# A change to a kernel

A Trainium2 kernel in raw Bass. Each change is traced through the code before it is run; then its result is given, and at the end why.

## The inputs

From the reference program:

~~~python
D_MODEL = 1024
BATCH = 1
SEQ = 2048
DEPTH = 1
DEC_BATCH = 8
DEC_SEQ = 16
PAST_LEN = 1024
CHUNK = 64
WINDOW = 128
WINDOW_CHUNKS = WINDOW // CHUNK
HEAD_DIM = 64
N_Q_HEADS = 8
N_KV_HEADS = 2
GROUP = N_Q_HEADS // N_KV_HEADS
ATTN_WIDTH = N_Q_HEADS * HEAD_DIM
KV_WIDTH = N_KV_HEADS * HEAD_DIM
CONV_CH = 512
CONV_K = 31
FFN_K = 3
D_FF = 2816
N_BUCKETS = 32
MAX_DISTANCE = 128
RMS_EPS = 1e-6
LN_EPS = 1e-5
NEG = -1e30
IN_SIZES = (ATTN_WIDTH, KV_WIDTH, KV_WIDTH, CONV_CH, CONV_CH, D_MODEL, D_MODEL)
IN_WIDTH = sum(IN_SIZES)
IN_SPLITS = tuple(int(s) for s in np.cumsum(IN_SIZES)[:-1])
kernel_name = "hybrid_swa_conformer_convffn_stream_step"
_drawn_inputs = setup_inputs
def setup_inputs(seed: int = 0) -> dict:
    key = jax.random.key(seed)
    ks = iter(jax.random.split(key, 40))
    f32 = jnp.float32
    def nrm(shape, scale):
        return jax.random.normal(next(ks), shape, f32) * scale
    def gain(shape):
        return 1.0 + nrm(shape, 0.05)
    L = DEPTH
    return {
        "x_prompt": nrm((BATCH, SEQ, D_MODEL), 1.0),
        "x_sample": nrm((DEC_BATCH, DEC_SEQ, D_MODEL), 1.0),
        "cache_k": nrm((L, DEC_BATCH, WINDOW, N_KV_HEADS, HEAD_DIM), 1.0),
        "cache_v": nrm((L, DEC_BATCH, WINDOW, N_KV_HEADS, HEAD_DIM), 1.0),
        "cache_conv": nrm((L, DEC_BATCH, CONV_K - 1, CONV_CH), 0.5),
        "cache_ffn": nrm((L, DEC_BATCH, FFN_K - 1, D_FF), 1.0),
        "c_prompt": nrm((BATCH, D_MODEL), 1.0),
        "c_sample": nrm((DEC_BATCH, D_MODEL), 1.0),
        "rel_table": nrm((N_BUCKETS, N_Q_HEADS), 0.5),
        "w_ada": nrm((L, D_MODEL, 6 * D_MODEL), 0.5 * D_MODEL ** -0.5),
        "b_ada": nrm((L, 6 * D_MODEL), 0.02),
        "g_pre_mix": gain((L, D_MODEL)),
        "g_post_mix": gain((L, D_MODEL)),
        "g_pre_ffn": gain((L, D_MODEL)),
        "g_post_ffn": gain((L, D_MODEL)),
        "w_in": nrm((L, D_MODEL, IN_WIDTH), D_MODEL ** -0.5),
        "sinks": nrm((L, N_Q_HEADS), 1.0),
        "w_o_attn": nrm((L, ATTN_WIDTH, D_MODEL), ATTN_WIDTH ** -0.5),
        "conv_w": nrm((L, CONV_K, CONV_CH), CONV_K ** -0.5),
        "conv_b": nrm((L, CONV_CH), 0.02),
        "ln_g": gain((L, CONV_CH)),
        "ln_b": nrm((L, CONV_CH), 0.02),
        "w_pw": nrm((L, CONV_CH, D_MODEL), CONV_CH ** -0.5),
        "w_out": nrm((L, D_MODEL, D_MODEL), D_MODEL ** -0.5),
        "w_gate": nrm((L, D_MODEL, D_FF), D_MODEL ** -0.5),
        "w_up": nrm((L, D_MODEL, D_FF), D_MODEL ** -0.5),
        "ffn_conv_w": nrm((L, FFN_K, D_FF), FFN_K ** -0.5),
        "ffn_conv_b": nrm((L, D_FF), 0.02),
        "w_down": nrm((L, D_FF, D_MODEL), D_FF ** -0.5),
    }
def setup_inputs(seed=0):
    import zlib
    import numpy as np
    out = dict(_drawn_inputs(seed))
    spreads = {}
    factors = {'g_post_mix': 3.793,
     'g_post_ffn': 4.095,
     'sinks': 8.0,
     'conv_b': 5.339,
     'ln_g': 3.453,
     'ln_b': 8.0,
     'ffn_conv_b': 8.0}
    for name, (base, spread) in spreads.items():
        noise = np.random.default_rng([zlib.crc32(name.encode()), seed]).standard_normal(out[name].shape)
        drawn = base * np.exp(spread * noise) if base else spread * noise
        out[name] = __import__('jax').numpy.asarray(drawn.astype(out[name].dtype))
    for name, factor in factors.items():
        out[name] = (out[name] * factor).astype(out[name].dtype)
    return out
~~~

## The kernel

This version passes the check below. Parts that the changes do not touch are left out, as marked.

~~~python
from contextlib import ExitStack, contextmanager
import numpy as np
import concourse.bass as bass
from concourse import mybir
ALU = mybir.AluOpType
ACT = mybir.ActivationFunctionType
AX = mybir.AxisListType
F32 = mybir.dt.float32
F16 = mybir.dt.float16
P = 128
D = 1024
KD = D // P
CHUNK = 64
HD = 64
CT = 4
TAPS = 31
FT = 22
FTAPS = 3
STREAMS = 8
SQ = 16
SKEYS = CHUNK + SQ
NVEC = 1 + STREAMS
# ... lines 23 to 25 left out
WSCALE = 64.0
UNSCALE = 1.0 / WSCALE
PROMPT = (704, 704, 640)
SAMPLE = (0, 0, STREAMS * SQ)
BLOCK = (352, 352, 384)
GROUPS = 3
T = 768
# ... lines 33 to 36 left out
U_IN, U_MIX, U_OUT, U_UP, U_DOWN, UNITS = 0, 30, 38, 46, 90, 106
KMAX = 11
T_IN, T_MIX, T_OUT, T_UP, T_DOWN, TILES = 0, 30, 46, 54, 98, 106
S_IN, S_MIX, S_OUT, S_UP, S_DOWN, STEPS = 0, 30, 46, 54, 98, 114
# ... lines 41 to 51 left out
SUM = events("pre", "mean", "var", "post", "ffn", "end")
# ... lines 53 to 55 left out
def steps_done(g, step, b=1):
    return 2 * (g * STEPS + step) + b + 1
def read_done(g, tile, parity, b):
    return g * TILES + tile + b + 1 - parity
def pieces(g, b):
    lo, hi = b * BLOCK[g], (b + 1) * BLOCK[g]
    if SAMPLE[g] and b == 1:
        return [(lo, PROMPT[g] - lo, False), (PROMPT[g], SAMPLE[g], True)]
    return [(lo, hi - lo, False)]
def streaming_layer(nc, x, w8, w11, w_ada, b_ada, cond, gains, rel, onehot, headmask, identity, sinks, sinks_s,
# ... lines 66 to 68 left out
    with ExitStack() as ctx:
# ... lines 70 to 73 left out
        def sem(name):
            return ctx.enter_context(nc.semaphore(name))
        main = bank("main", [P, 4, 512])
        ps_score = bank("ps_score", [P, 2, 512])
        ps_av = bank("ps_av", [P, 512])
        ps_pt = bank("ps_pt", [P, 512])
# ... lines 80 to 82 left out
        shared = sb("shared", [P, 18432])
        gates = shared[:, 0:16 * T].rearrange("p (m t) -> p m t", m=16)
        q = shared[:, 16 * T:20 * T].rearrange("p (m t) -> p m t", m=4)
        att = shared[:, 20 * T:24 * T].bitcast(F16).rearrange("p (s m t) -> p s m t", s=2, m=4)
# ... lines 87 to 90 left out
        dw = xres_words[:, 0:CT * T].rearrange("p (c t) -> p c t", c=CT)
# ... lines 92 to 101 left out
        yc = yc_words[:, :].bitcast(F16).rearrange("p (s c t) -> p s c t", s=2, c=CT)
# ... lines 103 to 106 left out
        kk = sb("kk", [P, CHUNK + T])
        vv = sb("vv", [P, CHUNK + T])
        glu = sb("glu", [P, CT, TAPS - 1 + 704])
        glu_s = sb("glu_s", [P, CT, STREAMS, TAPS - 1 + SQ])
        ks = sb("ks", [P, STREAMS, SKEYS])
        vw = sb("vw", [P, STREAMS, SKEYS])
# ... lines 113 to 115 left out
        newt, acc, acc_next = (small[:, n, :] for n in (0, 2, 4))
# ... lines 117 to 125 left out
        ident = sb("ident", [P, P])
        ones = sb("ones", [P, P])
        silu_c = sb("silu_c", [P, KD, NVEC])
# ... lines 129 to 143 left out
        cond_sb = shared[:, 0:KD * NVEC].rearrange("p (k n) -> p k n", k=KD)
        tanh_c = shared[:, 256:256 + KD * NVEC].rearrange("p (k n) -> p k n", k=KD)
# ... lines 146 to 151 stand in the diff
        first_in = sem("first_in")
        consts_in = sem("consts_in")
        x_in = [sem(f"x_in{b}") for b in range(2)]
        ada_in = [sem(f"ada_in{s}") for s in range(4)]
        w_in = [sem(f"w_in{s}") for s in range(2)]
        stored = sem("stored")
        w_hi = sem("w_hi")
        w_lo = sem("w_lo")
# ... lines 160 to 165 stand in the diff
        sq_ready = sem("sq_ready")
        out_sq = sem("out_sq")
# ... lines 168 to 171 left out
        ss_acc = sem("ss_acc")
        ss_mm = sem("ss_mm")
# ... lines 174 to 193 left out
        centred = sem("centred")
# ... lines 195 to 198 left out
        yc_ready = sem("yc_ready")
# ... lines 200 to 207 left out
        dve_conv = sem("dve_conv")
        act_own = sem("act_own")
        block = ctx.enter_context(nc.Block())
        class Own:
# ... lines 212 to 218 left out
            def link(self, ins):
                self.mark(ins)
                self.wait()
            @contextmanager
            def loop(self, lo, hi, steps):
                at = self.n
                with self.eng.Fori(lo, hi) as i:
                    self.extra = (i - lo) * steps
                    yield i
                assert self.n - at == steps, (self.n - at, steps)
                self.extra = 0
                self.n = at + steps * (hi - lo)
        firsts = [(cond_sb, cond), (rel_sb, rel), (oh_sb, onehot), (ident[:, :], identity)]
        consts = [(gain_sb[:, :, :], gains), (bada_sb[:, :], b_ada), (mask_sb[:, :], headmask), (sink_sb[:, :], sinks),
                  (sink_s_sb[:, :], sinks_s), (convw_sb[:, :, :], conv_w), (convb_sb[:, :], conv_b),
                  (lng_sb[:, :], ln_g), (lnb_sb[:, :], ln_b), (fw_sb[:, :, :], fconv_w), (fb_sb[:, :], fconv_b),
                  (ks[:, :, 0:CHUNK], k_hist), (vw[:, :, 0:CHUNK], v_hist),
                  (ffn_hist_sb[:, :, :, :], ffn_hist)] + [
                  (glu_s[:, c, :, 0:TAPS - 1], conv_hist[:, c, :, :]) for c in range(CT)]
        CONSTS = 16 * len(consts)
# ... lines 239 to 245 stand in the diff
            sp.dma_start(y[:, :, START[g] + c0:START[g] + c1], xres[:, :, c0:c1]).then_inc(stored, 16)
        def apply_steps(g, index):
# ... lines 248 to 252 left out
        def paired(g, step, unit, b):
            return steps_done(g, step - 1) + 2 * b + unit + 1
# ... lines 255 to 257 left out
        def _(sp):
            for dst, src in firsts:
                sp.dma_start(dst, src).then_inc(first_in, 16)
            def load_x(g, b, again=False):
                c = slice(b * BLOCK[g], (b + 1) * BLOCK[g])
                src = x[:, :, START[g] + c.start:START[g] + c.stop]
                dst = xres[:, :, c] if again else scratch[b][:, :, 0:BLOCK[g]]
                sp.dma_start(dst, src).then_inc(x_in[b], 16)
# ... lines 266 to 270 left out
            for dst, src in consts:
                sp.dma_start(dst, src).then_inc(consts_in, 16)
            for n in range(ADA_PAIRS):
                if n >= 4:
                    sp.wait_ge(ada_mm, n - 3)
                sp.dma_start(ada_raw[:, 2 * (n % 4):2 * (n % 4) + 2, :, :],
                             w_ada[2 * n:2 * n + 2, :, :, :].rearrange("u p k n -> p u k n"))\
                  .then_inc(ada_in[n % 4], 16)
# ... lines 279 to 286 stand in the diff
                        sp.wait_ge(ada_mm, ADA_PAIRS + 4 * (i - LATE_PAIR - 1) + s + 1)
                    sp.dma_start(ada_late[s], w_ada[bass.ds(2 * KD + 4 * (i - LATE_PAIR) + s, 1), :, :, :]
                                 .rearrange("u p k n -> p (u k) n")).then_inc(ada_in[s], 16)
            for g in range(GROUPS):
                if g > 0:
                    for s in range(2):
                        sp.wait_ge(w_lo, g * UNITS + s - 1)
                        unit8(s, s)
                    sp.wait_ge(mm, 2 * g * STEPS)
# ... lines 296 to 299 left out
                def units8(lo, hi, late=False):
                    with sp.Fori(lo, hi) as i:
# ... lines 302 to 309 stand in the diff
                        sp.wait_ge(att_ready, ITEM0[g + 1])
                        for b in range(2):
# ... lines 312 to 318 stand in the diff
                        units8(lo, hi)
                for lo, hi in ((0, 2), (2, KD)):
                    if lo > 0 and g < GROUPS - 1:
                        sp.wait_ge(gelu_ready, 2 * (g + 1) * FT)
                        load_x(g + 1, 0)
                    with sp.Fori(lo, hi) as i:
                        for s in range(2):
                            sp.wait_ge(w_lo, g * UNITS + U_DOWN + 2 * i + s - 1)
# ... lines 327 to 329 left out
            for b in range(2):
                sp.wait_ge(y_ready, 2 * (GROUPS - 1) + b + 1)
# ... lines 332 to 357 left out
        def _(pe):
            def split_product(out, s, kw, nk, moving, k0, cols, start, stop, parts=None):
# ... lines 360 to 369 left out
            def column_sums(g, kind, b):
                B = BLOCK[g]
                pe.wait_ge(ss_acc, ACC[kind, g, b])
                pe.matmul(ps_score[:, b, 0:B], ones[:, :], acc[:, b * B:(b + 1) * B], start=True, stop=True)\
                  .then_inc(ss_mm, 1)
            def token_sums(g, kind, b):
                B, Q = BLOCK[g], BLOCK[g] // 4
# ... lines 377 to 386 left out
            def spread(g, kind, b):
                Q = BLOCK[g] // 4
# ... lines 389 to 393 left out
            def psum_free(g, tile, b, parity):
                if isinstance(tile, int) and g * TILES + tile < 2:
                    return
                pe.wait_ge(free[parity], read_done(g, tile - 2, parity, b))
            def plain(g, unit, tile, parity, b):
                pe.wait_ge(w_lo, g * UNITS + unit + 1)
                psum_free(g, tile, b, parity)
                cols = slice(b * BLOCK[g], (b + 1) * BLOCK[g])
                split_product(main[:, 2 * parity + b, 0:BLOCK[g]], parity, 0, KD, hm, 0, cols,
                              True, True).then_inc(mm, 1)
# ... lines 404 to 415 left out
            def item_transpose(g, n):
                pe.wait_ge(probs, ITEM0[g] + n + 1)
                for r in range(4):
                    ins = pe.transpose(ps_pt[:, P * r:P * r + P], prob[:, P * r:P * r + P], ident[:, :])
                ins.then_inc(pt_ready, 1)
            def item_output(g, n):
                pe.wait_ge(pt_copied, ITEM0[g] + n + 1)
                for j in range(2):
                    ins = pe.matmul(ps_av[64 * j:64 * j + 64, P:P + 256], vtok[:, 64 * j:64 * j + 64],
                                    pt[:, 256 * j:256 * j + 256], start=True, stop=True)
                ins.then_inc(av_ready, 1)
            def sample_scores(g, n):
                item = ITEM0[g] + n
# ... lines 429 to 436 left out
            def sample_transpose(g, n):
                pe.wait_ge(probs, ITEM0[g] + n + 1)
                for s in range(4):
                    ins = pe.transpose(ps_pt[0:SKEYS, P * s:P * s + P], prob[:, SKEYS * s:SKEYS * s + SKEYS],
                                       ident[:, :])
                ins.then_inc(pt_ready, 1)
            def sample_output(g, n):
# ... lines 444 to 463 left out
                token_sums(0, "pre", b)
                spread(0, "pre", b)
# ... lines 466 to 498 stand in the diff
                for unit in range(2):
                    plain(g, unit, unit, unit, 0)
                if g > 0:
                    token_sums(g, "pre", 1)
                    spread(g, "pre", 1)
# ... lines 504 to 543 stand in the diff
                                  w_out_parts[:, slot]).then_inc(mm, 1)
                pe.wait_ge(mg_lo, g * 2 * KD + 2 * KD - 1)
                for n in range(2):
                    pe.wait_ge(w_lo, g * UNITS + U_OUT + n + 1)
                    out_pass(0, n, n, w_out_slot(n), 0)
                with pe.Fori(1, 4) as i:
                    for s in range(2):
                        pe.wait_ge(w_lo, g * UNITS + U_OUT + 2 * i + s + 1)
# ... lines 552 to 598 left out
        def _(act):
            own = Own(act, act_own)
            def high(g, unit, s, nk, steps, n=None):
                act.wait_ge(w_in[s], 8 * (g * UNITS + unit - s) + 16)
                if steps is not None:
                    act.wait_ge(mm, steps)
                dst = whl[:, s, 0, 0:nk, :] if n is None else w_out_parts[:, w_out_slot(n), 0]
                act.activation(dst, raw[:, s, 0:nk, :], ACT.Copy, scale=WSCALE)
                act.activation(raw[:, s, 0:nk, :], raw[:, s, 0:nk, :], ACT.Copy, scale=WSCALE).then_inc(w_hi, 1)
            def tile_read(g, step, b):
                act.wait_ge(mm, steps_done(g, step, b))
            def blk(g, b):
                return slice(b * BLOCK[g], (b + 1) * BLOCK[g])
# ... lines 612 to 617 left out
            def high_of_h(g, b, index, steps):
                for k in steps:
                    act.wait_ge(xa_ready, apply_base(g, index) + k + 1)
                    c0, w, _ = pieces(g, b)[-1 if k == KD else 0]
                    at = c0 - b * BLOCK[g]
# ... lines 623 to 632 left out
            def stage_prompt(g, n):
                item = ITEM0[g] + n
# ... lines 635 to 639 left out
            def exp_item(g, n, width):
                act.wait_ge(shifted, ITEM0[g] + n + 1)
                act.activation(esink[:, :], esink[:, :], ACT.Exp)
                act.activation(prob[:, 0:width], prob[:, 0:width], ACT.Exp).then_inc(exped, 1)
            def copy_prompt(g, n):
                act.wait_ge(pt_ready, ITEM0[g] + n + 1)
                act.activation(vtok[:, 0:P], ps_av[:, 0:P], ACT.Copy)
                act.activation(pt, ps_pt[:, :], ACT.Copy).then_inc(pt_copied, 1)
            def stage_sample(g, n):
# ... lines 649 to 651 left out
                for j in range(2):
                    for m in range(4):
                        ins = act.activation(
                            qz[64 * j:64 * j + 64, :, :].rearrange("p s (t h) -> p s t h", h=8)[:, :, :, 4 * j + m],
                            q[64 * j:64 * j + 64, m, c0:c0 + 4 * SQ].rearrange("p (s t) -> p s t", s=4), ACT.Copy)
                ins.then_inc(staged, 1)
            def copy_sample(g, n):
                act.wait_ge(pt_ready, ITEM0[g] + n + 1)
# ... lines 660 to 669 stand in the diff
                tile_read(g, step, b)
# ... lines 671 to 697 stand in the diff
            for g in range(GROUPS):
                B = BLOCK[g]
                if g == 0:
                    for b in range(2):
                        act.wait_ge(x_in[b], 16)
                        square(scratch[b][:, :, 0:B], squares_first[b][:, :, 0:B])
# ... lines 704 to 709 stand in the diff
                    square(scratch[1][:, :, 0:B], squares_later[:, :, 0:B])
                    act.wait_ge(y_ready, 2 * g)
                    all_high_of_h(g, 0, 0)
# ... lines 713 to 761 stand in the diff
                for b in range(2):
                    sqrt_of(g, "var", b)
                for b in range(2):
                    act.wait_ge(ln_ready, 2 * g + b + 1)
                    for c in range(CT):
                        ins = act.activation(dw[:, c, blk(g, b)], dw[:, c, blk(g, b)], ACT.Identity,
                                             scale=lng_sb[:, c:c + 1], bias=lnb_sb[:, c:c + 1])
                    own.link(ins)
                    act.activation(q[:, :, blk(g, b)], dw[:, :, blk(g, b)], ACT.Tanh).then_inc(silu_ready, 1)
                for b in range(2):
                    act.wait_ge(swish_ready, 2 * g + b + 1)
                    act.activation(yc[:, 0, :, blk(g, b)], dw[:, :, blk(g, b)], ACT.Copy).then_inc(yc_hi, 1)
                def mix(m, s, last=False):
                    high(g, U_MIX + m + 1, 1 - s, KD, steps_done(g, S_MIX + 2 * m - 1), 0 if last else None)
                    for b in range(2):
                        act.wait_ge(mg_ready, 2 * (g * KD + m) + b + 1)
                        act.activation(hm[:, 0, bass.ds(m, 1), blk(g, b)].rearrange("p o t -> p (o t)"),
                                       small[:, 2, blk(g, b)], ACT.Copy, scale=0.5 * UNSCALE).then_inc(mg_hi, 1)
# ... lines 780 to 913 left out
        def _(dve):
            own = Own(dve, dve_own)
            def blk(g, b):
                return slice(b * BLOCK[g], (b + 1) * BLOCK[g])
# ... lines 918 to 956 left out
            def feature_sum(dst, src):
                return dve.tensor_reduce(dst, src.rearrange("p k t -> p t k"), AX.X, ALU.add)
            def reciprocal_root(g, kind, b, scale, eps):
                Q = BLOCK[g] // 4
# ... lines 961 to 976 left out
            def over_tiles(a, n):
                return a.unsqueeze(1).broadcast_to([P, n, a.shape[1]])
# ... lines 979 to 1072 left out
            def sample_logits(g, n):
                dve.wait_ge(scores, ITEM0[g] + n + 1)
                own.link(dve.tensor_tensor(prob[:, 0:4 * SKEYS].rearrange("p (s w) -> p s w", s=4),
                                           ps_score[:, 0, 0:4 * SKEYS].rearrange("p (s w) -> p s w", s=4),
                                           over_tiles(bias_s[:, :], 4), ALU.add))
                shift_rows(SKEYS, sink_s_sb[:, 0:1].broadcast_to([P, 4]))
# ... lines 1079 to 1088 left out
            def normalise(g, n, keys):
                dve.wait_ge(exped, ITEM0[g] + n + 1)
                own.link(dve.tensor_reduce(rowsum[:, :], rows(keys), AX.X, ALU.add))
                own.link(dve.tensor_tensor(rowsum[:, :], rowsum[:, :], esink[:, :], ALU.add))
                own.link(dve.reciprocal(rowsum[:, :], rowsum[:, :]))
                dve.tensor_tensor(rows(keys), rows(keys), over_keys(rowsum[:, :], keys), ALU.mult).then_inc(probs, 1)
            def attention_out(g, n):
                dve.wait_ge(av_ready, ITEM0[g] + n + 1)
                src = ps_av[:, P:P + 256].rearrange("p (m t) -> p m t", m=4)
                cols = bass.ds(n * CHUNK, CHUNK)
                own.link(dve.tensor_copy(att[:, 0, :, cols], src))
                dve.tensor_tensor(att[:, 1, :, cols], src, att[:, 0, :, cols], ALU.subtract).then_inc(att_ready, 1)
            def sample_out(g, n):
# ... lines 1102 to 1104 left out
                hi, lo = (att[:, part, :, c0:c0 + 4 * SQ].rearrange("p m (s t) -> p m s t", s=4) for part in (0, 1))
                for m in range(4):
                    own.mark(dve.tensor_copy(hi[:, m], src[:, m]))
                own.wait()
# ... lines 1109 to 1121 stand in the diff
                    if sample:
                        out = glu_s[:, bass.ds(c, 1), :, TAPS - 1:TAPS - 1 + SQ].rearrange("p o s t -> p (o s) t")
                        value, gate = (a.rearrange("p (s t) -> p s t", t=SQ) for a in (value, gate))
# ... lines 1125 to 1127 left out
                ins.then_inc(free[1], 1)
# ... lines 1129 to 1132 left out
            def conv_taps(g, c, taps, count):
                parts = conv_parts(g)
                for j in taps:
                    for n, (c0, w, sample) in enumerate(parts):
# ... lines 1137 to 1145 left out
                        else:
                            dve.wait_ge(dve_conv, count + len(parts) * (j - 1) + n + 1)
                            ins = dve.scalar_tensor_tensor(out=out, in0=src, scalar=tap, in1=out,
                                                           op0=ALU.mult, op1=ALU.add)
                        ins.then_inc(dve_conv, 1)
            conv_done = [0]
            for g in range(GROUPS):
                B = BLOCK[g]
                if g == 0:
                    for b in range(2):
# ... lines 1156 to 1163 stand in the diff
                    for k in range(KD):
                        low_of_h(g, 0, 0, k)
                    reciprocal_root(g, "pre", 1, 1.0 / D, RMS_EPS)
# ... lines 1167 to 1169 left out
                if SAMPLE[g]:
                    dve.memset(qz, 0.0).then_inc(qz_cleared, 1)
# ... lines 1172 to 1222 stand in the diff
                    reciprocal_root(g, "var", b, 1.0 / (CT * P), LN_EPS)
                    dve.tensor_tensor(dw[:, :, blk(g, b)], dw[:, :, blk(g, b)], over_tiles(rstd(g, "var", b), CT),
                                      ALU.mult).then_inc(ln_ready, 1)
# ... lines 1226 to 1230 left out
                for b in range(2):
                    dve.wait_ge(yc_hi, 2 * g + b + 1)
                    dve.tensor_tensor(yc[:, 1, :, blk(g, b)], dw[:, :, blk(g, b)], yc[:, 0, :, blk(g, b)],
                                      ALU.subtract).then_inc(yc_ready, 1)
# ... lines 1235 to 1374 left out
def kernel(**inputs):
# ... lines 1376 to 1382 left out
    def tiles(w):
        return w.reshape(w.shape[0] // P, P, w.shape[1] // P, P).transpose(2, 1, 0, 3)
    w_in = a["w_in"][0]
    pairs = np.arange(512).reshape(2, 4, HD).transpose(1, 0, 2).reshape(-1)
    wq, wk, wv, wa, wb, wga, wgb = np.split(w_in, np.cumsum([512, 128, 128, 512, 512, 1024]), axis=1)
# ... lines 1388 to 1394 stand in the diff
    for j in range(4):
        rel4[j, :, j] = a["rel_table"]
    c_all = np.concatenate([a["c_prompt"], a["c_sample"]], axis=0)
# ... lines 1398 to 1401 left out
    ins = {
# ... lines 1403 to 1411 left out
        "headmask": np.tile(np.eye(8, dtype=np.float32), (SQ, 1)),
        "identity": np.eye(P, dtype=np.float32),
        "sinks": sink_rows,
        "sinks_s": np.tile(sinks, SQ)[:, None],
# ... lines 1416 to 1448 left out
        return np.concatenate([old, new.transpose(1, 2, 0)], axis=1).reshape(1, STREAMS, 128, 2, HD)
# ... lines 1450 to 1457 left out
~~~

## The check

Each version is built for the chip and then run in the instruction-level simulator with its race detector on. The run must end, and the outputs must be finite and agree with the reference within bounds. A version can fail by a data race, a semaphore race, a deadlock, NaN or inf, wrong values, a read of memory that it has not written, or a refusal by the build. The simulator fills memory that was never written with NaN and refuses most reads of bytes that still belong to an earlier tile. The race detector takes semaphore waits and drains, with what follows from them, as order. Queue order serves between TensorE's matmuls and transposes, except in the row-tile case below; on another engine it does not order a compute instruction's write after an earlier compute instruction's read, whatever the distance. It also counts as data races, when nothing orders them, two engines on one PSUM bank and 32-partition quadrant, reads included; two matmuls from different row tiles of one tiling mode into one bank and quadrant; and two Pool instructions in which different Q7 cores both read or both write the same 16 partitions, the cores being counted from each operand's start partition. A wait on an engine's compute instruction covers its earlier compute instructions. Most reads of SBUF or PSUM bytes last written under another tensor's name are refused, padding included.

## Change 1, to the kernel above

~~~diff
--- before.py
+++ after.py
@@ -146,6 +146,7 @@
         oh_sb = shared[:, 512:512 + 8 * 191].rearrange("p (x r) -> p x r", r=8)
         rel_sb = shared[:, 384:416]
         bias_prod = shared[:, 2304:2304 + SKEYS * 8].rearrange("p (w h) -> p w h", h=8)
+        ada_rows = shared[0:NVEC, 12288:12288 + 2 * D]
         ada_raw = shared[:, 4096:4096 + 8 * KD * P].rearrange("p (s k n) -> p s k n", s=8, k=KD)
         ada_late = [yc_words[:, n * KD * P:(n + 1) * KD * P].rearrange("p (k n) -> p k n", k=KD) for n in range(3)] + [
             small[:, 3:5, :].rearrange("p a t -> p (a t)")[:, 0:KD * P].rearrange("p (k n) -> p k n", k=KD)]
@@ -160,6 +161,8 @@
         mm = sem("mm")
         free = [sem(f"free{p}") for p in range(2)]
         ada_mm = sem("ada_mm")
+        ada_copied = sem("ada_copied")
+        ada_turned = sem("ada_turned")
         bias_mm = sem("bias_mm")
         cond_tanh = sem("cond_tanh")
         cond_ready = sem("cond_ready")
@@ -239,7 +242,7 @@
         FIRSTS = 16 * len(firsts)
         ADA_PAIRS = 2 * KD // 2
         ADA_LATE = 4 * KD
-        LATE_PAIR = 5
+        LATE_PAIR = 1
         OUTPUTS = 6 + 10
         def store_y(sp, g, b):
             c0, c1 = b * BLOCK[g], (b + 1) * BLOCK[g]
@@ -279,8 +282,8 @@
                 if n == 3:
                     for s in range(2):
                         unit8(s, s)
-            def late_units(i):
-                for s in range(4):
+            def late_units(i, slots):
+                for s in slots:
                     if isinstance(i, int):
                         sp.wait_ge(h_ready, 2)
                     else:
@@ -302,8 +305,8 @@
                         for s in range(2):
                             sp.wait_ge(w_lo, g * UNITS + 2 * i + s - 1)
                             unit8(2 * i + s, s)
-                        if late:
-                            late_units(i)
+                            if late:
+                                late_units(i, (2 * s, 2 * s + 1))
                 for lo, hi in ((1, U_OUT // 2), (U_OUT // 2, U_DOWN // 2)):
                     if lo > 1:
                         sp.wait_ge(yc_ready, 2 * g + 2)
@@ -312,7 +315,7 @@
                             load_x(g, b, again=True)
                     if g == 0 and lo == 1:
                         units8(lo, LATE_PAIR + 1)
-                        late_units(LATE_PAIR)
+                        late_units(LATE_PAIR, range(4))
                         units8(LATE_PAIR + 1, LATE_PAIR + ADA_LATE // 4, True)
                         units8(LATE_PAIR + ADA_LATE // 4, hi)
                     else:
@@ -466,33 +469,40 @@
             pe.wait_ge(cond_ready, 1)
             for n in range(ADA_PAIRS):
                 pe.wait_ge(ada_in[n % 4], 16 * (n // 4) + 16)
-                for u in range(2):
-                    for k in range(KD):
-                        ins = pe.matmul(ps_pt[:, NVEC * (2 * n + u):NVEC * (2 * n + u + 1)],
-                                        ada_raw[:, 2 * (n % 4) + u, k, :], silu_c[:, k, :],
-                                        start=(k == 0), stop=(k == KD - 1))
+                if n >= 2:
+                    pe.wait_ge(ada_copied, n - 1)
+                out = (ps_av, ps_pt)[n % 2][0:NVEC, 0:2 * P].rearrange("p (u n) -> p u n", u=2)
+                for k in range(KD):
+                    ins = pe.matmul(out, silu_c[:, k, :], ada_raw[:, 2 * (n % 4):2 * (n % 4) + 2, k, :],
+                                    start=(k == 0), stop=(k == KD - 1))
                 ins.then_inc(ada_mm, 1)
-            def late_products(i, half):
-                for s in range(4):
-                    pe.wait_ge(ada_in[s], 16 * (i - LATE_PAIR + 1 + ADA_PAIRS // 4))
-                    for k in range(KD):
-                        ins = pe.matmul(ps_score[:, half, bass.ds(256 + NVEC * (4 * (i - LATE_PAIR - 4 * half) + s),
-                                                                  NVEC)],
-                                        ada_late[s][:, k, :], silu_c[:, k, :], start=(k == 0), stop=(k == KD - 1))
-                    ins.then_inc(ada_mm, 1)
+            pe.wait_ge(ada_copied, ADA_PAIRS)
+            for u in range(2 * KD):
+                ins = pe.transpose(ps_pt[:, 256 + NVEC * u:256 + NVEC * u + NVEC], ada_rows[:, P * u:P * u + P],
+                                   ident[0:NVEC, 0:NVEC])
+            ins.then_inc(ada_turned, 1)
+            def late_product(i, half, s):
+                pe.wait_ge(ada_in[s], 16 * (i - LATE_PAIR + 1 + ADA_PAIRS // 4))
+                at = 256 + NVEC * (4 * (i - LATE_PAIR - 4 * half) + s)
+                for k in range(KD):
+                    ins = pe.matmul(ps_score[:, half, bass.ds(at, NVEC)],
+                                    ada_late[s][:, k, :], silu_c[:, k, :], start=(k == 0), stop=(k == KD - 1))
+                ins.then_inc(ada_mm, 1)
             PROMPT_ITEM = (item_scores, item_transpose, item_output)
-            SAMPLE_ITEM = (sample_scores, sample_transpose, sample_output)
-            def pair(g, n, item, kinds):
+            def pair(g, n, kinds=None, late=None):
+                def between(slot, part):
+                    if kinds and part is not None:
+                        kinds[part](g, n - 4)
+                    if late is not None:
+                        late_product(n, late, slot)
                 plain(g, 2 * n, 2 * n, 0, 0)
-                if kinds:
-                    kinds[0](g, item)
+                between(0, 0)
                 plain(g, 2 * n, 2 * n, 0, 1)
+                between(1, None)
                 plain(g, 2 * n + 1, 2 * n + 1, 1, 0)
-                if kinds:
-                    kinds[1](g, item)
+                between(2, 1)
                 plain(g, 2 * n + 1, 2 * n + 1, 1, 1)
-                if kinds:
-                    kinds[2](g, item)
+                between(3, 2)
             for g in range(GROUPS):
                 B = BLOCK[g]
                 pe.wait_ge(h_ready, 4 * g + 1)
@@ -504,40 +514,53 @@
                 pe.wait_ge(h_ready, 4 * g + 2)
                 for unit in range(2):
                     plain(g, unit, unit, unit, 1)
-                with pe.Fori(1, 3) as i:
-                    pair(g, i, None, None)
+                late = 0 if g == 0 else None
+                with pe.Fori(1, 4) as i:
+                    pair(g, i, late=late)
+                pair(g, 4, PROMPT_ITEM, late=late)
                 if g == 0:
-                    for i in range(3, LATE_PAIR):
-                        pair(g, i, i - 3, PROMPT_ITEM)
-                    for half in range(2):
-                        with pe.Fori(LATE_PAIR + 4 * half, LATE_PAIR + 4 * half + 4) as i:
-                            pair(g, i, i - 3, PROMPT_ITEM)
-                            late_products(i, half)
+                    with pe.Fori(5, 9) as i:
+                        pair(g, i, PROMPT_ITEM, late=1)
+                with pe.Fori(9 if g == 0 else 5, 14) as i:
+                    pair(g, i, PROMPT_ITEM)
+                plain(g, 28, 28, 0, 0)
+                if g < GROUPS - 1:
+                    item_scores(g, 10)
+                    plain(g, 28, 28, 0, 1)
+                    plain(g, 29, 29, 1, 0)
+                    item_transpose(g, 10)
+                    for b in range(2):
+                        column_sums(g, "mean", b)
+                    plain(g, 29, 29, 1, 1)
+                    item_output(g, 10)
                 else:
-                    with pe.Fori(3, 13) as i:
-                        pair(g, i, i - 3, PROMPT_ITEM)
-                if g < GROUPS - 1:
-                    pair(g, 13, 10, PROMPT_ITEM)
-                    pair(g, 14, None, None)
-                else:
-                    pair(g, 13, 10, SAMPLE_ITEM)
-                    pair(g, 14, 11, SAMPLE_ITEM)
-                for b in range(2):
-                    column_sums(g, "mean", b)
+                    sample_scores(g, 10)
+                    plain(g, 28, 28, 0, 1)
+                    sample_transpose(g, 10)
+                    plain(g, 29, 29, 1, 0)
+                    sample_output(g, 10)
+                    sample_scores(g, 11)
+                    plain(g, 29, 29, 1, 1)
+                    sample_transpose(g, 11)
+                    sample_output(g, 11)
+                    for b in range(2):
+                        column_sums(g, "mean", b)
                 for b in range(2):
                     token_sums(g, "var", b)
                     spread(g, "var", b)
+                def mix(m, s):
+                    pe.wait_ge(w_lo, g * UNITS + U_MIX + m + 1)
+                    for half, src in ((0, att), (1, yc)):
+                        if half == 1:
+                            pe.wait_ge(yc_ready, 2 * g + 2)
+                        for b in range(2):
+                            psum_free(g, T_MIX + 2 * m + half, b, half)
+                            split_product(main[:, 2 * half + b, 0:B], s, 4 * half, 4, src, 0,
+                                          slice(b * B, (b + 1) * B), True, True).then_inc(mm, 1)
                 pe.wait_ge(att_ready, ITEM0[g + 1])
-                pe.wait_ge(yc_ready, 2 * g + 2)
                 with pe.Fori(0, 4) as i:
                     for s in range(2):
-                        m = 2 * i + s
-                        pe.wait_ge(w_lo, g * UNITS + U_MIX + m + 1)
-                        for half, src in ((0, att), (1, yc)):
-                            for b in range(2):
-                                psum_free(g, T_MIX + 2 * m + half, b, half)
-                                split_product(main[:, 2 * half + b, 0:B], s, 4 * half, 4, src, 0,
-                                              slice(b * B, (b + 1) * B), True, True).then_inc(mm, 1)
+                        mix(2 * i + s, s)
                 def out_pass(b, n, s, slot, first):
                     pe.wait_ge(free[s], g * TILES + T_OUT + KD // 2 * b + first)
                     split_product(main[:, 2 * s + b, 0:B], s, 0, KD, hm, 0, slice(b * B, (b + 1) * B), True, True,
@@ -660,10 +683,12 @@
                 act.activation(vtok_s[0:SKEYS, :], ps_score[0:SKEYS, 1, :], ACT.Copy)
                 act.activation(pt[0:SKEYS, :], ps_pt[0:SKEYS, :], ACT.Copy).then_inc(pt_copied, 1)
             PROMPT_ITEM = (stage_prompt, lambda g, n: exp_item(g, n, 512), copy_prompt)
-            SAMPLE_ITEM = (stage_sample, lambda g, n: exp_item(g, n, 4 * SKEYS), copy_sample)
             def glu_tanh(g, step, b):
-                tile_read(g, step, b)
-                act.wait_ge(free[1], read_done(g, step - 1, 1, b))
+                if isinstance(step, int) and step == 0:
+                    act.wait_ge(mm, paired(g, S_IN, 0, b))
+                else:
+                    tile_read(g, step, b)
+                    act.wait_ge(free[1], read_done(g, step - 1, 1, b))
                 act.activation(small[:, 0, blk(g, b)], main[:, b, 0:BLOCK[g]], ACT.Tanh, scale=0.5 * UNSCALE)\
                    .then_inc(free[0], 1)
             def gate_tanh(g, step, parity, b):
@@ -671,27 +696,40 @@
                 act.activation(gates[:, bass.ds(step - 14, 1), blk(g, b)].rearrange("p o t -> p (o t)"),
                                main[:, 2 * parity + b, 0:BLOCK[g]], ACT.Tanh, scale=0.5 * UNSCALE)\
                    .then_inc(free[parity], 1)
-            def pair(g, n, item, kinds, what):
+            def q_tile(g, step, parity, b):
+                read_out(g, step, parity, b, q[:, step - 2, blk(g, b)], UNSCALE * HD ** -0.5).then_inc(free[parity], 1)
+            def kv_tile(g, step, parity, b):
+                dst, dst_s = ((kk, ks), (vv, vw))[parity]
+                if b == 0 and g > 0:
+                    own.link(act.activation(dst[:, 0:CHUNK], dst[:, PROMPT[g - 1]:PROMPT[g - 1] + CHUNK], ACT.Copy))
+                tile_read(g, step, b)
+                for c0, w, sample in pieces(g, b):
+                    at = c0 - b * BLOCK[g]
+                    src = main[:, 2 * parity + b, at:at + w]
+                    if sample:
+                        ins = act.activation(dst_s[:, :, CHUNK:SKEYS],
+                                             src.rearrange("p (s t) -> p s t", t=SQ), ACT.Copy, scale=UNSCALE)
+                    else:
+                        ins = act.activation(dst[:, CHUNK + c0:CHUNK + c0 + w], src, ACT.Copy, scale=UNSCALE)
+                ins.then_inc(free[parity], 1)
+            def pair(g, n, tile, kinds=None):
+                item = n - 4
                 if kinds:
                     kinds[0](g, item)
                 high(g, 2 * n + 1, 1, KD, steps_done(g, 2 * n - 1))
-                if what == "glu":
-                    glu_tanh(g, 2 * n, 0)
-                else:
-                    gate_tanh(g, 2 * n, 0, 0)
+                tile(g, 2 * n, 0, 0)
                 if kinds:
                     kinds[1](g, item)
-                if what == "glu":
-                    glu_tanh(g, 2 * n, 1)
-                else:
-                    gate_tanh(g, 2 * n, 0, 1)
+                tile(g, 2 * n, 0, 1)
                 high(g, 2 * n + 2, 0, KD, steps_done(g, 2 * n))
-                if what != "glu":
-                    gate_tanh(g, 2 * n + 1, 1, 0)
+                if tile is not glu_gate:
+                    tile(g, 2 * n + 1, 1, 0)
                 if kinds:
                     kinds[2](g, item)
-                if what != "glu":
-                    gate_tanh(g, 2 * n + 1, 1, 1)
+                if tile is not glu_gate:
+                    tile(g, 2 * n + 1, 1, 1)
+            def glu_gate(g, step, parity, b):
+                glu_tanh(g, step, b)
             def read_out(g, step, parity, b, dst, scale):
                 tile_read(g, step, b)
                 return act.activation(dst, main[:, 2 * parity + b, 0:BLOCK[g]], ACT.Copy, scale=scale)
@@ -704,6 +742,10 @@
                         sqrt_of(g, "pre", b)
                     high(0, 0, 0, KD, None)
                     high(0, 1, 1, KD, None)
+                    for n in range(ADA_PAIRS):
+                        act.wait_ge(ada_mm, n + 1)
+                        act.activation(ada_rows[:, 2 * P * n:2 * P * n + 2 * P],
+                                       (ps_av, ps_pt)[n % 2][0:NVEC, 0:2 * P], ACT.Copy).then_inc(ada_copied, 1)
                     all_high_of_h(g, 0, 0)
                 else:
                     act.wait_ge(x_in[1], 16 * (2 * g + 1))
@@ -713,49 +755,35 @@
                     sqrt_of(g, "pre", 1)
                 all_high_of_h(g, 1, 1)
                 for b in range(2):
-                    for m in range(2):
-                        act.wait_ge(mm, paired(g, S_IN, m, b))
-                        act.activation(q[:, m, blk(g, b)], main[:, 2 * m + b, 0:B], ACT.Copy,
-                                       scale=UNSCALE * HD ** -0.5).then_inc(free[m], 1)
-                        if b == 1:
-                            high(g, m + 2, m, KD, paired(g, S_IN, m, 1))
-                for m in range(2, 4):
-                    if m == 3:
-                        high(g, m + 1, 0, KD, steps_done(g, m - 1))
-                    for b in range(2):
-                        read_out(g, m, m - 2, b, q[:, m, blk(g, b)], UNSCALE * HD ** -0.5).then_inc(free[m - 2], 1)
-                for p, dst, dst_s in ((0, kk, ks), (1, vv, vw)):
-                    m = 4 + p
-                    high(g, m + 1, (m + 1) % 2, KD, steps_done(g, m - 1))
-                    if g > 0:
-                        own.link(act.activation(dst[:, 0:CHUNK], dst[:, PROMPT[g - 1]:PROMPT[g - 1] + CHUNK], ACT.Copy))
-                    for b in range(2):
-                        tile_read(g, m, b)
-                        for c0, w, sample in pieces(g, b):
-                            at = c0 - b * B
-                            src = main[:, 2 * p + b, at:at + w]
-                            if sample:
-                                ins = act.activation(dst_s[:, :, CHUNK:SKEYS],
-                                                     src.rearrange("p (s t) -> p s t", t=SQ), ACT.Copy, scale=UNSCALE)
-                            else:
-                                ins = act.activation(dst[:, CHUNK + c0:CHUNK + c0 + w], src, ACT.Copy, scale=UNSCALE)
-                        ins.then_inc(free[p], 1)
+                    glu_tanh(g, 0, b)
+                high(g, 2, 0, KD, paired(g, S_IN, 0, 1))
+                for n in range(1, 3):
+                    pair(g, n, q_tile)
+                pair(g, 3, kv_tile)
                 if g > 0:
                     act.wait_ge(stored, 16 * 2 * g)
                 for p in range(2):
-                    act.wait_ge(free[p], g * TILES + 6)
-                if g == 0:
-                    pair(g, 3, 0, PROMPT_ITEM, "glu")
-                with own.loop(4 if g == 0 else 3, 7, 0) as i:
-                    pair(g, i, i - 3, PROMPT_ITEM, "glu")
-                with own.loop(7, 13, 0) as i:
-                    pair(g, i, i - 3, PROMPT_ITEM, "gates")
+                    act.wait_ge(free[p], g * TILES + 8)
+                pair(g, 4, glu_gate, PROMPT_ITEM)
+                with own.loop(5, 7, 0) as i:
+                    pair(g, i, glu_gate, PROMPT_ITEM)
+                with own.loop(7, 14, 0) as i:
+                    pair(g, i, gate_tanh, PROMPT_ITEM)
                 if g < GROUPS - 1:
-                    pair(g, 13, 10, PROMPT_ITEM, "gates")
-                    pair(g, 14, None, None, "gates")
+                    pair(g, 14, gate_tanh, PROMPT_ITEM)
                 else:
-                    pair(g, 13, 10, SAMPLE_ITEM, "gates")
-                    pair(g, 14, 11, SAMPLE_ITEM, "gates")
+                    stage_sample(g, 10)
+                    high(g, 29, 1, KD, steps_done(g, 27))
+                    gate_tanh(g, 28, 0, 0)
+                    exp_item(g, 10, 4 * SKEYS)
+                    gate_tanh(g, 28, 0, 1)
+                    copy_sample(g, 10)
+                    high(g, 30, 0, KD, steps_done(g, 28))
+                    gate_tanh(g, 29, 1, 0)
+                    stage_sample(g, 11)
+                    exp_item(g, 11, 4 * SKEYS)
+                    gate_tanh(g, 29, 1, 1)
+                    copy_sample(g, 11)
                 for b in range(2):
                     act.wait_ge(centred, 2 * g + b + 1)
                     square(dw[:, :, blk(g, b)], q[:, :, blk(g, b)])
@@ -1109,13 +1137,14 @@
                 for m in range(4):
                     ins = dve.tensor_tensor(lo[:, m], src[:, m], hi[:, m], ALU.subtract)
                 ins.then_inc(att_ready, 1)
-            PROMPT_ITEM = (logits, lambda g, n: normalise(g, n, P), attention_out)
-            SAMPLE_ITEM = (sample_logits, lambda g, n: normalise(g, n, SKEYS), sample_out)
+            def glu_pass(c):
+                return 0 if isinstance(c, int) and c == 0 else 6 + 2 * c
             def glu_tile(g, c, b):
+                step = glu_pass(c)
                 th = small[:, 0, blk(g, b)]
-                dve.wait_ge(free[0], read_done(g, 6 + 2 * c, 0, b))
+                dve.wait_ge(free[0], read_done(g, step, 0, b))
                 own.link(dve.tensor_scalar(th, th, 0.5 * UNSCALE, 0.5 * UNSCALE, ALU.mult, ALU.add))
-                dve.wait_ge(mm, steps_done(g, 7 + 2 * c, b))
+                dve.wait_ge(mm, steps_done(g, step + 1, b))
                 for c0, w, sample in pieces(g, b):
                     at = c0 - b * BLOCK[g]
                     value, gate = main[:, 2 + b, at:at + w], small[:, 0, c0:c0 + w]
@@ -1156,8 +1185,8 @@
                         square_sum(g, "pre", b, squares_first[b][:, :, 0:B])
                         reciprocal_root(g, "pre", b, 1.0 / D, RMS_EPS)
                     bias_tables()
-                    dve.wait_ge(ada_mm, ADA_PAIRS)
-                    coefficients(ps_pt[:, 0:2 * KD * NVEC], 0)
+                    dve.wait_ge(ada_turned, 1)
+                    coefficients(ps_pt[:, 256:256 + 2 * KD * NVEC], 0)
                     modulated(g, 0, 0, scratch[0], rstd(g, "pre", 0))
                 else:
                     square_sum(g, "pre", 1, squares_later[:, :, 0:B])
@@ -1172,51 +1201,65 @@
                 if g > 0:
                     own.link(dve.tensor_copy(glu[:, :, 0:TAPS - 1],
                                              glu[:, :, PROMPT[g - 1]:PROMPT[g - 1] + TAPS - 1]))
-                def glu_pair(c, first_chunk=False):
-                    logits(g, c, first_chunk)
-                    normalise(g, c, P)
-                    for b in range(2):
-                        glu_tile(g, c, b)
-                    attention_out(g, c)
-                if g == 0:
-                    glu_pair(0, True)
-                with own.loop(1 if g == 0 else 0, CT, 10) as c:
-                    glu_pair(c)
-                dve.wait_ge(free[1], read_done(g, 13, 1, 1))
+                for b in range(2):
+                    glu_tile(g, 0, b)
                 per_tile = TAPS * len(conv_parts(g))
-                def gate_pair(c, half, item, kinds):
-                    count = conv_done[0] + c * per_tile
-                    taps = (range(0, 16), range(16, TAPS))[half]
-                    if kinds:
-                        kinds[0](g, item)
-                    conv_taps(g, c, taps[:8], count)
-                    if kinds:
-                        kinds[1](g, item)
-                    conv_taps(g, c, taps[8:], count)
-                    if kinds:
-                        kinds[2](g, item)
-                with own.loop(0, 3, 16) as c:
-                    gate_pair(c, 0, 2 * c + 4, PROMPT_ITEM)
-                    gate_pair(c, 1, 2 * c + 5, PROMPT_ITEM)
-                if g < GROUPS - 1:
-                    gate_pair(3, 0, 10, PROMPT_ITEM)
-                    gate_pair(3, 1, None, None)
-                else:
-                    gate_pair(3, 0, 10, SAMPLE_ITEM)
-                    gate_pair(3, 1, 11, SAMPLE_ITEM)
+                def taps(c, lo, hi):
+                    conv_taps(g, c, range(lo, hi), conv_done[0] + c * per_tile)
+                def glu_whole(c):
+                    dve.wait_ge(free[1], read_done(g, glu_pass(c) + 1, 1, 1))
+                glu_whole(0)
+                taps(0, 0, TAPS)
+                def item_pair(item, c, lo, hi, glu_c=None):
+                    logits(g, item, g == 0 and isinstance(item, int) and item == 0)
+                    mid = (lo + hi) // 2
+                    taps(c, lo, mid)
+                    normalise(g, item, P)
+                    if glu_c is not None:
+                        glu_tile(g, glu_c, 0)
+                    taps(c, mid, hi)
+                    attention_out(g, item)
+                    if glu_c is not None:
+                        glu_tile(g, glu_c, 1)
+                THIRDS = (0, 11, 21, TAPS)
+                item_pair(0, 0, 0, 0, 1)
+                glu_whole(1)
+                item_pair(1, 1, THIRDS[0], THIRDS[1], 2)
+                item_pair(2, 1, THIRDS[1], THIRDS[2], 3)
+                item_pair(3, 1, THIRDS[2], THIRDS[3])
+                glu_whole(3)
+                with own.loop(2, CT, 24) as c:
+                    for third in range(3):
+                        item_pair(3 * c - 2 + third, c, THIRDS[third], THIRDS[third + 1])
                 conv_done[0] += CT * per_tile
-                dve.wait_ge(dve_conv, conv_done[0])
                 if g == 0:
                     dve.wait_ge(ada_mm, ADA_PAIRS + ADA_LATE)
                     for half in range(2):
                         coefficients(ps_score[:, half, 256:256 + 2 * KD * NVEC], 2 + 2 * half)
-                for b in range(2):
-                    feature_sum(acc[:, blk(g, b)], dw[:, :, blk(g, b)]).then_inc(ss_acc, 1)
-                for b in range(2):
-                    dve.wait_ge(ss_mm, SUM["mean", g, b])
-                    own.link(dve.tensor_scalar(newt[:, blk(g, b)], ps_score[:, b, 0:B], 1.0 / (CT * P), None, ALU.mult))
-                    dve.tensor_tensor(dw[:, :, blk(g, b)], dw[:, :, blk(g, b)], over_tiles(newt[:, blk(g, b)], CT),
-                                      ALU.subtract).then_inc(centred, 1)
+                def channel_sums():
+                    dve.wait_ge(dve_conv, conv_done[0])
+                    for b in range(2):
+                        feature_sum(acc[:, blk(g, b)], dw[:, :, blk(g, b)]).then_inc(ss_acc, 1)
+                def centre():
+                    for b in range(2):
+                        dve.wait_ge(ss_mm, SUM["mean", g, b])
+                        own.link(dve.tensor_scalar(newt[:, blk(g, b)], ps_score[:, b, 0:B], 1.0 / (CT * P), None,
+                                                   ALU.mult))
+                        dve.tensor_tensor(dw[:, :, blk(g, b)], dw[:, :, blk(g, b)],
+                                          over_tiles(newt[:, blk(g, b)], CT), ALU.subtract).then_inc(centred, 1)
+                if g < GROUPS - 1:
+                    logits(g, 10)
+                    channel_sums()
+                    normalise(g, 10, P)
+                    centre()
+                    attention_out(g, 10)
+                else:
+                    for item in (10, 11):
+                        sample_logits(g, item)
+                        normalise(g, item, SKEYS)
+                        sample_out(g, item)
+                    channel_sums()
+                    centre()
                 for b in range(2):
                     square_sum(g, "var", b, q[:, :, blk(g, b)])
                 for b in range(2):
@@ -1388,7 +1431,7 @@
     glu_units = np.stack([tiles(wb), tiles(wa)], axis=1).reshape(8, P, KD, P)
     mix_units = np.concatenate([tiles(a["w_o_attn"][0][pairs]), tiles(a["w_pw"][0])], axis=2)
     up_units = np.stack([tiles(a["w_gate"][0]), tiles(a["w_up"][0])], axis=1).reshape(2 * FT, P, KD, P)
-    w8 = np.concatenate([tiles(wq[:, pairs]), tiles(wk), tiles(wv), glu_units, tiles(wga), tiles(wgb),
+    w8 = np.concatenate([glu_units[:2], tiles(wq[:, pairs]), tiles(wk), tiles(wv), glu_units[2:], tiles(wga), tiles(wgb),
                          mix_units, tiles(a["w_out"][0]), up_units], axis=0)
     w11 = tiles(a["w_down"][0]).reshape(KD, P, 2, KMAX, P).transpose(0, 2, 1, 3, 4).reshape(2 * KD, P, KMAX, P)
     rel4 = np.zeros((4, 32, 4, 8), np.float32)
~~~

### Trace

1. Hunks in order.
- `ada_rows`: `shared[0:9, 12288:14336]`, inside the words of `q` (12288 to 15360).
- Semaphores `ada_copied`, `ada_turned` added; `LATE_PAIR` goes from 5 to 1.
- SP: `late_units` takes `slots`, two per unit.
- PE: ada products have `silu_c` stationary, output `[9, 2, 128]` in `ps_av`/`ps_pt`, then 16 transposes into `ps_pt[:, 256:400]`.
- PE: `late_products` becomes `late_product`, spread between the passes of `pair`; items start at pair 4; tail and `mix` reordered.
- ACT: `glu_tanh` at step 0, `q_tile`, `kv_tile`, ada copies, new `pair` and tail.
- DVE: coefficients from `ps_pt[:, 256:400]`; GLU tile 0 and its convolution first, taps interleaved with items; sums and centring moved.
- Host: `w8` begins with two GLU units.

2. Is `ada_rows` sound? `ada_raw` covers 4096 to 12288, so it ends where `ada_rows` begins. ACT writes 256 columns per n, and n = 0..7 fills 2048. PE reads them after `pe.wait_ge(ada_copied, ADA_PAIRS)`, so all eight copies are done. The first write of `q` is `q_tile(g, 2, ...)`, which waits on `mm` from a PE instruction issued later than the transposes; the Trainium skill's TensorE page says matmuls complete in program order. The overlap is ordered.

3. Are the ada banks sound? For n = 2, PE waits `ada_copied >= 1` before rewriting `ps_av`; for n = 3, `>= 2` before `ps_pt`; for n = 7, `>= 6`. ACT's copy n waits `ada_mm >= n + 1`. Each matmul has K = 128, M = 9, N = 256, 1024 bytes in one bank. Transposes take `[9, 128]` with `ident[0:9, 0:9]` and give `[128, 9]`, columns 256 to 399. DVE waits `ada_turned`. A later `item_transpose` waits `probs >= 1`, which DVE raises after `coefficients`. Whether the bias products use `ps_av` is in lines left out.

4. Can the ada exchange hang? SP waits `ada_mm >= n - 3` at n = 4..7. PE at pair 2 needs copy 0; ACT reaches it after `high(0, 0)` and `high(0, 1)`, whose units SP issues at n = 3. No cycle shows among these lines.

5. Late counts. At i = 1, `ada_in[s]` holds 32 from the eight pairs; the wait is `16 * (1 - 1 + 1 + 2) = 48`, met by the first late DMA. At i = 8 the wait is 160, after 2 + 8 DMAs. SP covers i = 1 with `late_units(LATE_PAIR, range(4))` and 2..8 with `units8(2, 9, True)`; slot reuse waits `8 + 4 * (i - 2) + s + 1`, exactly the previous trip's product. Columns at half 0, i = 4, s = 3 are 256 + 9 * 15 to 400; half 1 repeats for i = 5..8. All 32 products land.

6. Does the new place of the late product meet a reader of `ps_score`? Trips 1 to 3 have no item. At pair 4, `pair(g, 4, PROMPT_ITEM, late=late)` runs `between(0, 0)`: first `kinds[part](g, n - 4)`, that is `item_scores(0, 0)`, then at once `late_product(4, 0, 0)`, which writes `ps_score[:, 0, 364:373]`. DVE meanwhile runs `logits(g, 0, ...)`.

7. Which banks hold prompt scores? The score lines are left out, but the size is fixed by printed ones: an item has 64 queries by 8 heads, handled as four blocks of 128 columns (`prob[:, P * r:P * r + P]`, `exp_item(g, n, 512)`), thus 512 fp32 columns per partition. The old code kept late results in columns 256 to 399 of both `ps_score` banks while prompt items ran, so 512 columns in one bank would have destroyed them. Scores therefore occupy 256 columns in each of the two banks, and `logits` reads both.

8. Does any wait separate them? Between `item_scores` and the slot 0 product PE meets only `pe.wait_ge(ada_in[s], ...)`. For i = 4 that DMA follows `w_lo >= 7` and the product of trip 3, neither of which follows item 0's logits. Slot 1 comes after one more `plain`, whose waits (`w_lo`, `free[0]`) concern pass 8's weights and ACT's read of pass 6. Only slots 2 and 3, behind `item_transpose` and `probs`, are ordered. In the removed form all four products followed `kinds[2]`, whose `pt_copied` wait implied `probs` and so finished logits. That order is lost. The Trainium skill's PSUM page states that different columns of one bank and quadrant still collide between a TensorE write and a VectorE read. At i = 5 the same happens in bank 1 with item 1.

9. A second place: `dw` is the first half of the `xres` words, which `store_y` reads. For g = 1, ACT's `act.wait_ge(stored, 16 * 2 * g)` now stands after `pair(g, 3, kv_tile)`, whereas `glu_tanh(g, 0, b)` comes before it. In the printed lines DVE's `taps(0, 0, TAPS)` follows only `glu_whole(0)`, so the chain from `stored` through the GLU tanh no longer covers its writes. A direct wait could be in the omitted part of `conv_taps`, so this stays possible only.

10. Other places. `item_pair` spans 3c − 2 + third: c = 2 gives items 4..6, c = 3 gives 7..9, then 10; counts agree. ACT's `glu_gate` for n = 4..6 gives steps 8, 10, 12, matching `glu_pass(c) = 6 + 2c` for c = 1..3, and host unit order agrees with q at 2..5, k and v at 6, 7. In `mix`, the first half reads only `att`, already awaited; `yc_ready` precedes the second.

11. Ranking: the score-bank conflict in group 0 lacks any ordering and comes first; the `dw` store in group 1 would be the same class. Numbers and counts otherwise hold. The forecast is a data race, PE's late product against DVE's logits in one PSUM bank.

Verdict before the run: it fails with a data race (chance of passing: 13 in 100).

### Result

The version failed with a semaphore race.

~~~text
SemaphoreRace: Activation (I-7904) increments semaphore 115:free1 from 2 to 3 and is not ordered after DVE (I-10803)'s wait for it >= 2, which can be met by DVE (I-10801) (incremented it to 2) and also by this update: on hardware the wait may pass after either.
~~~

## Trying a fix

DVE's I-10801 raises `free[1]` to 2 in `glu_tile(g, 0, 1)`; `glu_whole(0)` waits for 2. ACT's I-7904 is the first `q_tile` increment of step 3. PE's pass 3, b = 0, waits only for 1, so ACT may increment before DVE's second increment, and PE's b = 1 wait has the same hole. Reading step 1 on DVE and step 3 on ACT set it off. ACT must first wait for both DVE increments. Three unordered accesses are mended too: steps 6 to 8's late products beside `logits`, by putting slots 0 and 1 ahead of the scores; the late `coefficients`, reading `ps_score` while PE may write item 10's scores, by moving them behind `logits(g, 10)`; step 9's `dw` writes, by waiting for `stored` before the first GLU tanh.

~~~diff
--- before.py
+++ after.py
@@ -497,7 +497,9 @@
                         late_product(n, late, slot)
                 plain(g, 2 * n, 2 * n, 0, 0)
-                between(0, 0)
+                between(0, None)
+                between(1, None)
+                if kinds:
+                    kinds[0](g, n - 4)
                 plain(g, 2 * n, 2 * n, 0, 1)
-                between(1, None)
                 plain(g, 2 * n + 1, 2 * n + 1, 1, 0)
                 between(2, 1)
@@ -755,12 +757,13 @@
                     sqrt_of(g, "pre", 1)
                 all_high_of_h(g, 1, 1)
+                if g > 0:
+                    act.wait_ge(stored, 16 * 2 * g)
                 for b in range(2):
                     glu_tanh(g, 0, b)
                 high(g, 2, 0, KD, paired(g, S_IN, 0, 1))
+                act.wait_ge(free[1], read_done(g, 1, 1, 1))
                 for n in range(1, 3):
                     pair(g, n, q_tile)
                 pair(g, 3, kv_tile)
-                if g > 0:
-                    act.wait_ge(stored, 16 * 2 * g)
                 for p in range(2):
                     act.wait_ge(free[p], g * TILES + 8)
@@ -1233,8 +1236,4 @@
                         item_pair(3 * c - 2 + third, c, THIRDS[third], THIRDS[third + 1])
                 conv_done[0] += CT * per_tile
-                if g == 0:
-                    dve.wait_ge(ada_mm, ADA_PAIRS + ADA_LATE)
-                    for half in range(2):
-                        coefficients(ps_score[:, half, 256:256 + 2 * KD * NVEC], 2 + 2 * half)
                 def channel_sums():
                     dve.wait_ge(dve_conv, conv_done[0])
@@ -1250,4 +1249,8 @@
                 if g < GROUPS - 1:
                     logits(g, 10)
+                    if g == 0:
+                        dve.wait_ge(ada_mm, ADA_PAIRS + ADA_LATE)
+                        for half in range(2):
+                            coefficients(ps_score[:, half, 256:256 + 2 * KD * NVEC], 2 + 2 * half)
                     channel_sums()
                     normalise(g, 10, P)
~~~

ACT's increment to 3 now follows both increments that DVE and PE count, and `glu_tile(g, 0, 1)` needs nothing from ACT beyond tanh 0, so no cycle shows. The product counts stay the same, and SP issues slots 0 and 1 before unit 2i + 1. The stores likely precede SP's later units. The risks are left-out lines: a scratch of `coefficients` shared with the item's logits, the bank of the bias products, and another hidden race. Passing is somewhat likelier than not. Chance of passing: 60 in 100.

The patched version passed the check.

The run confirms that the patched version passes; it was not run on a chip. The `free[1]` wait cures the reported fault and gives up some overlap of ACT's q tiles with DVE's first GLU tile. The other three changes are not proven, as none ran alone. "Three unordered accesses" guesses at left-out lines: `conv_taps` may itself wait for `stored`, and the body of `item_scores`, with any waits in it, is not shown. The try's sentence that SP issues slots 0 and 1 before unit 2i + 1 holds for i = 2 to 8 only: for i = 1, `units8(lo, LATE_PAIR + 1)` issues units 2 and 3 before `late_units(LATE_PAIR, range(4))`.

## Why change 1 failed

A wait for at least a count is safe from an increment that it did not count and that could help to meet it only if that increment is ordered after the wait or after the increments counted. That rule is the checker's, as the message shows.

A chip could be harmed too. PE's `psum_free` for tile 3, b = 1 may pass early, and PE then writes `main[:, 3]` while DVE still reads it; the Trainium skill's PSUM page says such a collision can return wrong data.

In the kernel before the change ACT reached `gate_tanh` of step 15 only after `exp_item` had waited `shifted` for item 4, whose logits DVE issued after its `free[1]` wait.

The trace in hindsight. No step followed `free[1]` from one engine to the other; step 8 touched only `free[0]`, for another purpose. Step 10 checked that `glu_pass` and the ACT steps agree and closed there, as if matching step numbers kept the shared counters in order. Step 11's "Numbers and counts otherwise hold" passed over the handover, and its forecast named the wrong class.

The printed lines were enough to suspect it, though which engine raises `w_lo` is left out. Between DVE's read of tile 1 and ACT's of tile 3 stand `high(g, 2, 0, KD, paired(g, S_IN, 0, 1))` and `pair(g, 1, q_tile)`, with no printed wait on DVE's b = 1 read. The wait `act.wait_ge(free[p], g * TILES + 8)`, raised from `+ 6`, comes only after the q and kv tiles.

Steps 6 to 8 named another fault, the first late products beside DVE's logits. It was not the one reported, and no run tested it alone. The patched version does not have it: slots 0 and 1 precede `item_scores`, and slots 2 and 3 follow `item_transpose`, which waits `probs`.

Step 9's suspicion about `stored` was rightly left open; the patched version moves that wait ahead of the first GLU tanh, which does not show that the move was needed. The late counts in step 5 recount correctly. No step asked whether DVE's late `coefficients`, which read both `ps_score` banks after item 9, are ordered against PE's `item_scores(0, 10)`; the body of `item_scores` is left out, and the patched version moves those reads behind `logits(g, 10)`.

To carry over. When tiles are reordered so that a counting semaphore passes from one engine's increments to another's, check every wait that the second engine's increments could help to meet without being counted by it: they must be ordered after that wait, or after the increments that it counts. A wait in the second engine for the first one's last increment is one way to get this order; the kernel before the change got it through `shifted`.
